# A change to a kernel

A Trainium2 kernel in raw Bass. Each change is traced through the code before it is run; then its result is given, and at the end why.

## The inputs

From the reference program:

~~~python
D_MODEL = 1024
BATCH = 1
SEQ = 256
DEPTH = 2
N_MIXERS = 2
N_A = (DEPTH + 1) // 2
N_B = DEPTH // 2
EPS = 1e-6
A_HEADS = 4
A_DQK = D_MODEL // 8
A_DV = D_MODEL // 4
A_CHUNK = 64
A_TOK = 2 * A_HEADS * A_DQK + 2 * A_HEADS * A_DV + 2 * A_HEADS
B_HEADS = 16
B_KV_HEADS = 2
B_GROUP = B_HEADS // B_KV_HEADS
B_HD = D_MODEL // 16
B_WINDOW = 128
B_BLOCK = 128
B_TOK = (B_HEADS + 2 * B_KV_HEADS) * B_HD
ROT_DIM = B_HD // 4
ROPE_THETA = 500000.0
N_MEM = 256
M_HEADS = 4
M_HD = D_MODEL // 8
M_Q = M_HEADS * M_HD
A_IN = A_TOK + M_Q
B_IN = B_TOK + M_Q
A_OUT = A_HEADS * A_DV + M_Q
B_OUT = B_HEADS * B_HD + M_Q
D_FF = 256 * ((8 * D_MODEL // 3 + 255) // 256)
HEAD_DIM = 64
BLOCK_Q = 128
NORM_EPS = 1e-6
MLA_HEADS = 8
MLA_Q_RANK = 256
MLA_KV_RANK = 128
MLA_NOPE = 64
MLA_ROPE = 32
MLA_V = 64
ROPE_BASE = 10000.0
DIFF_HEADS = 4
DIFF_QK = 64
DIFF_V = 2 * DIFF_QK
DIL_CONFIGS = ((128, 1), (512, 4), (2048, 16))
DIL_GROUPS = len(DIL_CONFIGS)
DIL_HEADS_PER_GROUP = 4
def setup_inputs(seed=0):
    out = dict(first_inputs(seed))
    for name, value in second_inputs(seed + 1).items():
        if name != "x":
            out[name + "_2"] = value
    return out
def setup_inputs(seed=0):
    import zlib
    import numpy as np
    out = dict(_drawn_inputs(seed))
    spreads = {}
    factors = {'mem_norm_g': 7.283,
     'xa_q_norm_g': 8.0,
     'xa_k_norm_g': 8.0,
     'a_h_norm_g': 2.908,
     'b_q_norm_g': 8.0,
     'b_k_norm_g': 8.0,
     'b_sinks': 38.272,
     'ev_cq_g_2': 5.752,
     'ev_ckv_g_2': 3.177,
     'ev_lam_k2_2': 34.456,
     'ffn_conv_b_2': 5.046,
     'ev_lam_q1_2': 8.0,
     'ev_lam_k1_2': 8.0,
     'ev_subln_g_2': 8.0,
     'ev_post_g_2': 3.341,
     'od_pre_g_2': 3.13,
     'od_post_g_2': 3.967,
     'ffn_post_g_2': 2.774}
    for name, (base, spread) in spreads.items():
        noise = np.random.default_rng([zlib.crc32(name.encode()), seed]).standard_normal(out[name].shape)
        drawn = base * np.exp(spread * noise) if base else spread * noise
        out[name] = __import__('jax').numpy.asarray(drawn.astype(out[name].dtype))
    for name, factor in factors.items():
        out[name] = (out[name] * factor).astype(out[name].dtype)
    return out
~~~

## The kernel

This version passes the check below. Parts that the changes do not touch are left out, as marked.

~~~python
from contextlib import ExitStack
import numpy as np
import concourse.bass as bass
from concourse import mybir
F32 = mybir.dt.float32
F32R = mybir.dt.float32r
I32 = mybir.dt.int32
ALU = mybir.AluOpType
ACT = mybir.ActivationFunctionType
AX = mybir.AxisListType.X
P = 128
D = 1024
T = 256
KD = D // P
# ... lines 15 to 22 left out
STAGE_UNITS = [
    ("mem", [16] * 4),
    ("ffn1_0", FFN_UNITS), ("mix_a", [16] * 14 + [12] * KD), ("ffn2_0", FFN_UNITS),
# ... lines 26 to 29 left out
OUT_TILES = {12: 1, 8: 1, 4: 2}
LATE_SCALED = ("mix_a", "ffn2_0", "ffn1_1", "mix_b", "ffn2_1", "mix_e", "mix_o")
# ... lines 32 to 37 left out
NORMS = ["mem", "ffn1_0", "mix_a", "ffn2_0", "ffn1_1", "mix_b", "ffn2_1",
# ... lines 39 to 41 left out
def split_below(split, c, cnt, upto):
    while cnt.split < min(upto, c.units):
        split(c, cnt.split, None)
        cnt.split += 1
def split_hi(c, u, turn):
# ... lines 47 to 50 left out
    if u >= SPLIT:
        c.act.wait_ge(c.unit_done, u - SPLIT + 1 + step)
    for s in (slice(0, n // 2), slice(n // 2, n)):
        c.act.activation(c.whi[:, slot, s], c.wraw[:, raw, s], ACT.Copy).then_inc(c.hi_ready, 1)
def split_lo(c, u, turn):
    step = 0 if turn is None else turn[0] * turn[1]
    raw, slot, n = u % RAW, u % SPLIT, SIZES[u]
    for half, s in enumerate((slice(0, n // 2), slice(n // 2, n))):
        c.dve.wait_ge(c.hi_ready, 2 * u + half + 1 + step * 2)
        last = c.dve.tensor_tensor(c.wlo[:, slot, s], c.wraw[:, raw, s], c.whi[:, slot, s].bitcast(F32), ALU.subtract)
    last.then_inc(c.lo_ready, 1)
def load_unit(c, u, turn):
    step = 0 if turn is None else turn[0] * turn[1]
    n = SIZES[u]
    if u >= RAW:
        c.sp.wait_ge(c.lo_ready, u - RAW + 1 + step)
    off = int(OFFSETS[u]) if turn is None else turn[0] * (turn[1] * n * P) + int(OFFSETS[u])
    src = c.stream[bass.ds(off, n * P)].rearrange("(p n) -> p n", p=P)
    c.sp.dma_start(c.wraw[:, u % RAW, 0:n], src).then_inc(c.raw_in[u % RAW], 16)
def load_stage(c, name, sizes):
    u, end = FIRST_UNIT[name], FIRST_UNIT[name] + len(sizes)
    while u < end:
# ... lines 73 to 76 left out
        if laps > 1:
            with c.sp.Fori(0, laps) as lap:
# ... lines 79 to 91 left out
        last = pe.matmul(out, a, b, start=start and i == 0, stop=stop and i == 2, skip_group_check=skip)
# ... lines 93 to 96 left out
def first_products_pe(c, cnt, bank, u, ready, late):
    for k in range(KD):
        if late and k == KD - 1:
            norm_sum_pe(c, cnt)
        c.pe.wait_ge(ready[0], ready[1] + k)
        for half in range(2):
            last = mm3(c.pe, bank[:, half * T:(half + 1) * T], *block(c, u, half * KD + k),
                       c.xhi[:, k, :], c.xlo[:, k, :], k == 0 and half == 0, k == KD - 1, skip=True)
    return last
def norm_sum_pe(c, cnt):
    cnt.sq += KD
    c.pe.wait_ge(c.sq_added, cnt.sq)
# ... lines 109 to 112 left out
    c.pe.matmul(c.ps_sum[:, 0:T], c.mean_d[:, :], c.acc[:, :], start=True, stop=True).then_inc(c.sum_done, 1)
    cnt.norm += 1
def act_step(c, cnt, ins):
    cnt.step += 1
    ins.then_inc(c.act_steps, 1)
    c.act.wait_ge(c.act_steps, cnt.step)
def logs_act(c):
    c.act.preload_act_table_set("natural_log_exp_and_others")
def inverse_root_act(c, cnt, dst, src):
    act_step(c, cnt, c.act.activation(dst, src, ACT.Ln, bias=c.eps[:, 0:1]))
    return c.act.activation(dst, dst, ACT.Exp, scale=-0.5)
def inverse_act(c, cnt):
    c.act.wait_ge(c.sum_done, cnt.norm + 1)
    inverse_root_act(c, cnt, c.inv[:, :], c.ps_sum[:, 0:T]).then_inc(c.inv_ready, 1)
    cnt.norm += 1
# ... lines 128 to 136 stand in the diff
        cnt.xn += 1
def normed_dve(c, cnt, src, gain):
    inverse_dve(c, cnt)
    for k in range(KD + 1):
        if k < KD:
            c.dve.scalar_tensor_tensor(c.xn[:, k, :], src[:, k, :], c.gains[:, gain + k:gain + k + 1],
                                       c.inv[:, :], ALU.mult, ALU.mult).then_inc(c.xn_ready, 1)
        if k:
            c.dve.wait_ge(c.xhi_ready, cnt.xn + k)
            c.dve.tensor_tensor(c.xlo[:, k - 1, :], c.xn[:, k - 1, :], c.xhi[:, k - 1, :].bitcast(F32),
                                ALU.subtract).then_inc(c.xlo_ready, 1)
    cnt.xn += KD
def tile(k, turn, tiles):
    return slice(k * T, (k + 1) * T) if turn is None else bass.ds(turn * (tiles * T) + k * T, T)
def ahead_hi_act(c, cnt, n, turn, step):
# ... lines 152 to 154 left out
def ahead_dve(c, gain, n, turn):
    s = tile(n, turn, 2)
    g = c.gains[:, gain + n:gain + n + 1] if turn is None else c.gains[:, bass.ds(turn * 2 + gain + n, 1)]
# ... lines 158 to 162 left out
def ffn_pe(c, cnt, name):
    pe, u0, g0 = c.pe, FIRST_UNIT[name], cnt.out
    late = name in LATE_SCALED
    if name != "ffn1_0" and not late:
        norm_sum_pe(c, cnt)
    def up(j, turn):
# ... lines 169 to 174 left out
        if j == 0:
            last = first_products_pe(c, cnt, bank, u, (c.xlo_ready, cnt.xn + 1), late)
        else:
            for half in range(2):
                for k in range(KD):
                    last = mm3(pe, bank[:, half * T:(half + 1) * T], *block(c, u, half * KD + k),
                               c.xhi[:, k, :], c.xlo[:, k, :], k == 0, k == KD - 1)
        last.then_inc(c.unit_done, 1)
# ... lines 183 to 193 left out
    def down(n, turn):
# ... lines 195 to 197 left out
        for half in range(2):
            u = u0 + 2 * n + half
            pe.wait_ge(c.lo_ready, u + 1 + step * 2)
            for i in range(NF // 2):
                k = half * (NF // 2) + i
# ... lines 203 to 206 left out
            last.then_inc(c.unit_done, 1)
    down(0, None)
    down(1, None)
    with pe.Fori(0, KD // 2 - 1) as lap:
        for n in range(2, 4):
            down(n, lap)
    cnt.out = g0 + KD
    cnt.xn += KD
    cnt.ffn += 1
def hidden_slice(turn, j):
    return slice(j * T, (j + 1) * T) if turn is None else bass.ds(turn * (4 * T) + j * T, T)
def tap(c, conv, j, side, which, turn):
    col = conv + (side * NF + j) * 4 + which
    return c.taps[:, col:col + 1] if turn is None else c.taps[:, bass.ds(turn * 16 + col, 1)]
def ffn_act(c, cnt, name, conv, after, ahead):
    act, u0, g0 = c.act, FIRST_UNIT[name], cnt.out
# ... lines 223 to 230 stand in the diff
        step = 0 if turn is None else turn * 4
        n = NF * cnt.ffn + j
        split_hi(c, u0 + j + 2, None if turn is None else (turn, 4))
        act.wait_ge(c.unit_done, u0 + j + 1 + step)
        act.activation(c.gate[:, j % 2, :], c.ps_gemm[:, (g0 + j) % 4, 0:T], ACT.Silu).then_inc(c.gate_ready, 1)
        act.wait_ge(c.bank_free, g0 + j + 1 + step)
        act.activation(c.hhi[:, hidden_slice(turn, j)], c.hid[:, j % 2, :], ACT.Copy).then_inc(c.hid_hi_ready, 1)
    def silu(j, step):
        if late:
            act.wait_ge(c.bank_free, g0 + j + 1 + step)
        else:
            act.wait_ge(c.conv_ready, NF * cnt.conv + j + 1 + step)
        act.activation(c.gate[:, j % 2, :], c.cv[:, j % 2, 0, :], ACT.Silu).then_inc(c.gate_ready, 1)
    def rounded(j, turn, step):
        act.wait_ge(c.hid_ready, NF * cnt.two + j + 1 + step)
        act.activation(c.hhi[:, hidden_slice(turn, j)], c.hid[:, j % 2, :], ACT.Copy).then_inc(c.hid_hi_ready, 1)
    def convolved(j, turn):
        step = 0 if turn is None else turn * 4
        split_hi(c, u0 + j + 2, None if turn is None else (turn, 4))
        if j:
            silu(j - 1, step)
        if not late:
            act.wait_ge(c.unit_done, u0 + j + 1 + step)
            if NF * cnt.two + j >= 2:
                act.wait_ge(c.hid_ready, NF * cnt.two + j - 1 + step)
        for side in range(0 if late else 2):
            act.activation(c.cv[:, j % 2, side, :], c.ps_gemm[:, (g0 + j) % 4, side * T:(side + 1) * T], ACT.Identity,
                           bias=tap(c, conv, j, side, 3, turn),
                           scale=tap(c, conv, j, side, 2, turn)).then_inc(c.tap_ready, 1)
        if j:
            rounded(j - 1, turn, step)
    if conv is None and not late:
# ... lines 263 to 267 left out
    else:
# ... lines 269 to 278 left out
        cnt.conv += not late
    logs_act(c)
    u0, g0 = u0 + NF, g0 + NF
    def output(n, turn):
        step = 0 if turn is None else turn * 2
        for half in range(1 if n == KD - 1 else 2):
            u = u0 + 2 * n + half + 2
            if u < c.units:
                split_hi(c, u, None if turn is None else (turn, 4))
        act.wait_ge(c.bank_free, g0 + n + 1 + step)
        if cnt.sq + n >= 2:
            act.wait_ge(c.sq_added, cnt.sq + n - 1 + step)
        act.activation(c.sq[:, n % 2, :], after[:, n * T:(n + 1) * T] if turn is None else
                       after[:, bass.ds(turn * (2 * T) + n * T, T)], ACT.Square).then_inc(c.sq_ready, 1)
        if ahead:
            ahead_hi_act(c, cnt, n, turn, step)
    with act.Fori(0, KD // 2 - 1) as lap:
        for n in range(2):
            output(n, lap)
    output(KD - 2, None)
    output(KD - 1, None)
    cnt.ffn += 1
    cnt.out += NF + KD
    cnt.sq += KD
    cnt.split = min(u0 + 2 * KD + 1, c.units)
    if ahead:
        cnt.xn += KD
    if conv is None:
        split_below(split_hi, c, cnt, u0 + 2 * KD + 2)
# ... lines 308 to 314 stand in the diff
        inverse_dve(c, cnt)
    def rest(j, turn):
        step = 0 if turn is None else turn * 4
        dve.wait_ge(c.hid_hi_ready, NF * cnt.ffn + j + 1 + step)
        s = hidden_slice(turn, j)
        dve.tensor_tensor(c.hlo[:, s], c.hid[:, j % 2, :], c.hhi[:, s].bitcast(F32),
                          ALU.subtract).then_inc(c.hid_lo_ready, 1)
    def gated(j, turn):
        step = 0 if turn is None else turn * 4
        split_lo(c, u0 + j + 2, None if turn is None else (turn, 4))
        dve.wait_ge(c.gate_ready, NF * cnt.ffn + j + 1 + step)
        dve.tensor_tensor(c.hid[:, j % 2, :], c.gate[:, j % 2, :], c.ps_gemm[:, (g0 + j) % 4, T:2 * T],
                          ALU.mult).then_inc(c.bank_free, 1)
        rest(j, turn)
    def gate(j, step):
        dve.wait_ge(c.gate_ready, NF * cnt.ffn + j + 1 + step)
        dve.tensor_tensor(c.hid[:, j % 2, :], c.gate[:, j % 2, :], c.cv[:, j % 2, 1, :], ALU.mult).then_inc(c.hid_ready, 1)
    def convolved(j, turn):
        step = 0 if turn is None else turn * 4
        m = NF * cnt.conv + j
        split_lo(c, u0 + j + 2, None if turn is None else (turn, 4))
# ... lines 336 to 338 left out
        if late:
            dve.wait_ge(c.unit_done, u0 + j + 1 + step)
# ... lines 341 to 344 left out
        for back in () if late else (1, 2):
            for side in range(2):
# ... lines 347 to 349 left out
                ins = dve.scalar_tensor_tensor(v, bank[:, side * T:(side + 1) * T - back],
                                               tap(c, conv, j, side, 2 - back, turn), v, ALU.mult, ALU.add)
# ... lines 352 to 355 left out
    if conv is None and not late:
        with dve.Fori(0, NF // 4) as lap:
            for j in range(4):
                gated(j, lap)
        for j in range(NF // 4 * 4, NF):
            gated(j, None)
    else:
        for j in range(4):
            convolved(j, None)
        with dve.Fori(0, NF // 4 - 1) as lap:
            for j in range(4, 8):
                convolved(j, lap)
        for j in range(NF // 4 * 4, NF):
            convolved(j, None)
        gate(NF - 1, 0)
        rest(NF - 1, None)
        cnt.conv += not late
# ... lines 373 to 379 stand in the diff
        dve.wait_ge(c.unit_done, u0 + 2 * n + 2 + step * 2)
        bank = c.ps_gemm[:, (g0 + n % 2) % 4, 0:T]
        s = slice(n * T, (n + 1) * T) if turn is None else bass.ds(turn * (2 * T) + n * T, T)
        if conv is None:
            ins = dve.scalar_tensor_tensor(c.x2[:, s], bank, 0.5, c.x2[:, s], ALU.mult, ALU.add)
        else:
            ins = dve.tensor_copy(c.xn2[:, s], bank)
        ins.then_inc(c.bank_free, 1)
        if ahead is not None:
            dve.wait_ge(c.bank_free, g0 + n + 1 + step)
            ahead_dve(c, ahead, n, turn)
        add_squares(c, cnt, n, n == 0 and turn is None, step)
        if ahead is not None:
            ahead_lo_dve(c, cnt, n, turn, step)
    output(0, None)
    output(1, None)
    with dve.Fori(0, KD // 2 - 2) as lap:
        for n in range(2, 4):
            output(n, lap)
    output(KD - 2, None)
    output(KD - 1, None)
# ... lines 401 to 407 stand in the diff
        split_below(split_lo, c, cnt, u0 + 2 * KD + 2)
def add_squares(c, cnt, n, first, step):
    c.dve.wait_ge(c.sq_ready, cnt.sq + n + 1 + step)
    if first:
        if cnt.norm:
            c.dve.wait_ge(c.sum_done, cnt.norm)
        ins = c.dve.tensor_copy(c.acc[:, :], c.sq[:, n % 2, :])
    else:
        c.dve.wait_ge(c.sq_added, cnt.sq + n + step)
        ins = c.dve.tensor_tensor(c.acc[:, :], c.acc[:, :], c.sq[:, n % 2, :], ALU.add)
    ins.then_inc(c.sq_added, 1)
def all_squares_act(c, cnt, src, written, value, step=1, ahead=False):
    for k in range(KD):
        c.act.wait_ge(written, value + step * k)
        if cnt.sq + k >= 2:
            c.act.wait_ge(c.sq_added, cnt.sq + k - 1)
        c.act.activation(c.sq[:, k % 2, :], src[:, k, :], ACT.Square).then_inc(c.sq_ready, 1)
        if ahead:
            ahead_hi_act(c, cnt, k, None, 0)
    cnt.sq += KD
    if ahead:
        cnt.xn += KD
def all_squares_dve(c, cnt):
    for k in range(KD):
# ... lines 432 to 437 stand in the diff
        if k < KD:
            c.dve.scalar_tensor_tensor(c.xn[:, k, :], c.xn[:, k, :], c.gains[:, gain + k:gain + k + 1],
                                       c.inv[:, :], ALU.mult, ALU.mult).then_inc(c.post_scaled, 1)
        if 0 < k <= KD:
            c.dve.wait_ge(c.post_scaled, KD * cnt.post + k)
            c.dve.tensor_tensor(c.x[:, k - 1, :], c.x[:, k - 1, :], c.xn[:, k - 1, :], ALU.add).then_inc(c.post_added, 1)
            if ahead is not None:
                c.dve.wait_ge(c.post_added, KD * cnt.post + k)
                ahead_dve(c, ahead, k - 1, None)
        if ahead is not None and 1 < k <= KD + 1:
            ahead_lo_dve(c, cnt, k - 2, None, 0)
        if k >= lag and cnt.post < 3:
            add_squares(c, cnt, k - lag, k == lag, 0)
    if ahead is not None:
        cnt.xn += KD
    split_below(split_lo, c, cnt, cnt.split + 1)
    cnt.post += 1
    cnt.sq += KD
def post_norm_act(c, cnt, ahead=False):
    inverse_act(c, cnt)
    if cnt.post == 3:
        return
    all_squares_act(c, cnt, c.x, c.post_added, KD * cnt.post + 1, ahead=ahead)
    split_below(split_hi, c, cnt, cnt.split + 1)
    cnt.post += 1
# ... lines 463 to 473 left out
def feature_tiles_pe(c, cnt, u, tiles, ks, x_hi, x_lo, ready=None, done=True, late=False):
    c.pe.wait_ge(c.lo_ready, u + 1)
    for t in range(tiles):
        if t % 2 == 0:
            bank = next_bank(c, cnt)
        if ready is not None and ks == KD:
            if t == 0:
                last = first_products_pe(c, cnt, bank, u, ready, late)
# ... lines 482 to 487 left out
    if done:
        last.then_inc(c.unit_done, 1)
def token_unit_pe(c, u, banks, width, ks, per, part, x_hi, x_lo, first_block=0):
    c.pe.wait_ge(c.lo_ready, u + 1)
    for tt in range(2):
        for j in range(per):
            k = part * per + j
# ... lines 495 to 498 left out
    last.then_inc(c.unit_done, 1)
def token_tiles_pe(c, cnt, u, units, width, ks, x_hi, x_lo, first_block=0):
    banks = [next_bank(c, cnt), next_bank(c, cnt)]
    for i in range(units):
        token_unit_pe(c, u + i, banks, width, ks, ks // units, i, x_hi, x_lo, first_block)
def split_for(split, c, cnt, u):
    split_below(split, c, cnt, u + 1 + SPLIT)
def take(c, cnt, u, dst, src_cols, scale=None, tt=None):
    split_for(split_lo, c, cnt, u)
    c.dve.wait_ge(c.unit_done, u + 1)
    src = bank_of(c, cnt.out)[:, src_cols] if not isinstance(src_cols, tuple) else src_cols[0](bank_of(c, cnt.out))
    if tt is not None:
        ins = c.dve.tensor_scalar(dst, src, c.inv_col[:, tt:tt + 1], None, ALU.mult)
    else:
        both = c.inv[:, :].unsqueeze(1).to_broadcast([P, 2, T])
        dst, src = (v.rearrange("p (k t) -> p k t", t=T) for v in (dst, src))
        if scale is None:
            ins = c.dve.tensor_tensor(dst, src, both, ALU.mult)
        else:
            ins = c.dve.scalar_tensor_tensor(dst, src, scale, both, ALU.mult, ALU.mult)
    ins.then_inc(c.bank_free, 1)
    cnt.out += 1
def copy_out(c, cnt, u, dst):
    split_for(split_lo, c, cnt, u)
    c.dve.wait_ge(c.unit_done, u + 1)
    c.dve.tensor_copy(dst, bank_of(c, cnt.out)).then_inc(c.bank_free, 1)
# ... lines 525 to 528 left out
        last = c.pe.transpose(c.ps_t[:, tt:tt + 1], c.inv[0:1, tt * P:(tt + 1) * P], c.ident[0:1, 0:1])
# ... lines 530 to 536 left out
def head_squares_act(c, cnt, src, ready, value):
# ... lines 538 to 540 left out
    c.act.activation(c.hsq[:, 0:src.shape[-1]], src, ACT.Square).then_inc(c.hn_sq, 1)
# ... lines 542 to 548 left out
def head_sum_pe(c, cnt, mean, width, parts=1):
# ... lines 550 to 554 left out
        last = c.pe.matmul(c.ps_sum[:, 0:width], mean[:, :], c.hsq[:, i * width:(i + 1) * width],
                           start=i == 0, stop=i == parts - 1)
# ... lines 557 to 569 left out
def prob_block(c, job, slot, b):
    if not job.differ:
        return c.ss[:, slot, b * P:(b + 1) * P]
    per = job.width // P
    h, k = divmod(b, per)
    return c.ss[:, slot, 2 * h * job.width + k * P:2 * h * job.width + (k + 1) * P]
def scores_pe(c, job, n, bank, part=None):
    half = -(-len(job.scores) // 2)
    maps = job.scores if part is None else job.scores[:half] if part == 0 else job.scores[half:]
# ... lines 579 to 587 left out
        last = c.pe.transpose(c.ps_t[:, b % 4 * P:(b % 4 + 1) * P], prob_block(c, job, n % 3, b), c.ident[:, :])
# ... lines 589 to 603 left out
        last = c.act.activation(e, e, ACT.Exp, bias=c.small[:, s, 16 + h:17 + h], accum_out=c.small[:, s, 32 + h:33 + h])
# ... lines 605 to 657 left out
def outputs_dve(c, cnt, job, n, bank):
# ... lines 659 to 666 left out
    else:
        c.dve.wait_ge(c.values_done, n + 1)
        dst, tiles = job.raw
        c.dve.tensor_copy(dst, bank[:, 0:tiles * P].rearrange("p (n t) -> p n t", t=P)).then_inc(c.values_taken, 1)
def attention_pe(c, cnt, jobs, after=None):
# ... lines 672 to 693 left out
def attention_act(c, cnt, jobs, after=None):
# ... lines 695 to 706 left out
def attention_dve(c, cnt, jobs, after=None):
# ... lines 708 to 731 left out
def query_gain_dve(c, cnt, gain):
    dve_step(c, cnt, c.dve.tensor_tensor(c.qk_gain[:, :], c.gains[:, gain:gain + 1], c.gains[:, gain + 1:gain + 2], ALU.mult))
# ... lines 734 to 742 left out
def project_pe(c, cnt, u0, ks, y_ready):
    c.pe.wait_ge(*y_ready)
    per = OUT_TILES[ks]
    for i in range(KD // per):
        feature_tiles_pe(c, cnt, u0 + i, per, ks, c.y_hi, c.y_lo)
def project_act(c, cnt, u0, ks, src, ahead=False):
    per = OUT_TILES[ks]
    wide = min(per, 2)
    for n in range(0, KD, wide):
        u = u0 + n // per
        split_below(split_hi, c, cnt, u + 3 if u < u0 + (KD - 1) // per else u + 2)
        cnt.out += 1
        for k in range(n, n + wide):
            c.act.wait_ge(c.bank_free, cnt.out)
            if cnt.sq >= 2:
                c.act.wait_ge(c.sq_added, cnt.sq - 1)
            c.act.activation(c.sq[:, k % 2, :], src[:, k, :], ACT.Square).then_inc(c.sq_ready, 1)
            cnt.sq += 1
            if ahead:
                ahead_hi_act(c, cnt, k, None, 0)
    if ahead:
        cnt.xn += KD
    if src is c.x:
        split_below(split_hi, c, cnt, u + 3)
def project_dve(c, cnt, u0, ks, post, ahead=None):
    per = OUT_TILES[ks]
# ... lines 769 to 775 stand in the diff
        if post:
            ins = c.dve.tensor_copy(c.xn2[:, s], bank)
        else:
            ins = c.dve.tensor_tensor(c.x2[:, s], c.x2[:, s], bank, ALU.add)
        ins.then_inc(c.bank_free, 1)
        cnt.out += 1
        for k in range(n, n + wide):
            if ahead is not None:
                c.dve.wait_ge(c.bank_free, cnt.out)
                ahead_dve(c, ahead, k, None)
            add_squares(c, cnt, k, k == 0, 0)
            if ahead is not None:
                ahead_lo_dve(c, cnt, k, None, 0)
    if not post:
        split_below(split_lo, c, cnt, u + 3)
    cnt.sq += KD
    if ahead is not None:
        cnt.xn += KD
def memory_pe(c, cnt):
    norm_sum_pe(c, cnt)
    feature_tiles_pe(c, cnt, 0, 2, KD, c.xhi, c.xlo, (c.xlo_ready, 1))
    cnt.xn += KD
    feature_tiles_pe(c, cnt, 1, 2, KD, c.xhi, c.xlo)
    banks = [next_bank(c, cnt), next_bank(c, cnt)]
    token_unit_pe(c, 2, banks, 4 * P, KD, KD // 2, 0, c.xhi, c.xlo)
    norm_sum_pe(c, cnt)
# ... lines 802 to 809 stand in the diff
    c.act.wait_ge(c.x_in, 16)
# ... lines 811 to 820 stand in the diff
    split_below(split_lo, c, cnt, 3)
    c.dve.wait_ge(c.x_in, 16)
# ... lines 823 to 828 stand in the diff
def mix_a_pe(c, cnt, a):
    pe, u0 = c.pe, FIRST_UNIT["mix_a"]
    for i in range(6):
        feature_tiles_pe(c, cnt, u0 + i, 2, KD, c.xhi, c.xlo, (c.xlo_ready, cnt.xn + 1) if i == 0 else None, late=True)
        if i == 1:
            inverse_columns_pe(c, cnt)
        if 1 <= i <= 4:
            head_sum_pe(c, cnt, c.mean_128, 2 * T)
    cnt.xn += KD
    gates = next_bank(c, cnt)
    for side in range(2):
        for k in range(KD):
            last = pe.matmul(gates[0:4, side * T:(side + 1) * T], c.w_gate[:, k, 4 * side:4 * side + 4], c.xn[:, k, :],
                             start=k == 0, stop=k == KD - 1)
    last.then_inc(c.gates_done, 1)
# ... lines 844 to 863 left out
    for h in range(A_HEADS):
        last = pe.matmul(c.ps_s[:, h * T:(h + 1) * T], c.one_row[0:4, h, :], a.neg_m[0:4, :], start=True, stop=True)
# ... lines 866 to 887 left out
        last = pe.matmul(bank[:, h * P:(h + 1) * P], a.k[:, h, P:T], a.q[:, h, P:T], start=True, stop=True)
# ... lines 889 to 909 left out
def mix_a_act(c, cnt, a):
    act, u0 = c.act, FIRST_UNIT["mix_a"]
    inverse_act(c, cnt)
    act.dma_start(a.norm_gain, c.dram["a_norm"].to_broadcast([P, D])).then_inc(c.a_gain_in, 16)
    g0 = cnt.out
    for i in range(6):
        split_for(split_hi, c, cnt, u0 + i)
# ... lines 917 to 920 left out
        elif i < 4:
# ... lines 922 to 928 left out
    def unit(i):
        split_for(split_hi, c, cnt, u0 + 6 + i)
    def output_gates(chunk):
        act.wait_ge(c.inv_columns, cnt.columns)
        for tt in range(2):
            act.wait_ge(c.unit_done, u0 + 12 + 2 * chunk)
# ... lines 935 to 962 left out
    for tt in range(2):
        for h in range(A_HEADS):
# ... lines 965 to 968 left out
            act.activation(c.hsq[:, i % 2 * A_V:(i % 2 + 1) * A_V], bank_of(c, cnt.out)[:, 0:A_V], ACT.Square,
# ... lines 970 to 980 left out
def mix_a_dve(c, cnt, a, gain):
    dve, u0 = c.dve, FIRST_UNIT["mix_a"]
    inverse_dve(c, cnt)
    for i in range(6):
        dst, scale = ((c.mq, None), (a.q, P ** -0.5), (a.k, None))[i // 2]
        take(c, cnt, u0 + i, pair(dst, i % 2), slice(0, 2 * T), scale)
        if i == 0:
            query_gain_dve(c, cnt, c.g_xa[0])
        elif i < 3:
# ... lines 990 to 992 left out
        elif i < 5:
# ... lines 994 to 1001 left out
    dve_step(c, cnt, dve.tensor_scalar(a.gi[0:4, :], a.gi[0:4, :], c.gate_bias[0:4, 0:1], None, ALU.add))
    dve_step(c, cnt, dve.tensor_scalar(a.z[0:4, :], a.z[0:4, :], c.gate_bias[0:4, 1:2], None, ALU.add))
# ... lines 1004 to 1024 left out
    def unit(i):
        split_for(split_lo, c, cnt, u0 + 6 + i)
# ... lines 1027 to 1043 left out
        last = dve.tensor_scalar(a.w0[:, h, :], c.ps_s[:, h * T:(h + 1) * T], a.g_col[:, h:h + 1], 0.0, ALU.add, ALU.min)
    for h in range(A_HEADS):
        last = dve.tensor_scalar(a.w1[:, h, :], c.ps_s[:, h * T + P:(h + 1) * T], a.g_col[:, 4 + h:5 + h], 0.0,
                                 ALU.add, ALU.min)
# ... lines 1048 to 1100 left out
def space_b(c):
# ... lines 1102 to 1104 left out
    b.gain = rows.take(B_GROUPS * B_HD)
    b.qk = [room.take(B_GROUPS * B_HD).rearrange("p (h d) -> p h d", d=B_HD) for _ in range(2)]
    b.sq = rows.take(B_GROUPS * B_HD)
# ... lines 1108 to 1114 left out
    b.freq, b.half = room.take(B_ROT), room.take(2 * B_ROT)
# ... lines 1116 to 1136 left out
def mix_b_pe(c, cnt, b):
    pe, u0 = c.pe, FIRST_UNIT["mix_b"]
    for i in range(2):
        feature_tiles_pe(c, cnt, u0 + i, 2, KD, c.xhi, c.xlo, (c.xlo_ready, cnt.xn + 1) if i == 0 else None, late=True)
# ... lines 1141 to 1185 left out
def mix_b_act(c, cnt, b):
    act, u0 = c.act, FIRST_UNIT["mix_b"]
    inverse_act(c, cnt)
    for dst, src in ((b.gain, c.dram["b_gain"].to_broadcast([P, B_GROUPS * B_HD])), (b.mask, c.dram["b_mask"]),
                     (b.sinks, c.dram["b_sinks"].to_broadcast([P, 16])), (b.freq, c.dram["b_freq"].to_broadcast([P, B_ROT])),
                     (b.pos_raw, c.dram["positions"])):
        act.dma_start(dst, src).then_inc(c.b_in, 16)
    g0 = cnt.out
    jobs, n = memory_jobs(c), cnt.job
    def squares(tt):
# ... lines 1196 to 1198 left out
        act.activation(b.sq, b.qk[tt].rearrange("p h d -> p (h d)"), ACT.Square).then_inc(c.b_squares_ready, 1)
# ... lines 1200 to 1202 left out
    for i in range(2):
        split_for(split_hi, c, cnt, u0 + i)
# ... lines 1205 to 1207 left out
    split_for(split_hi, c, cnt, u0 + 2)
    head_inverse_act(c, cnt, 2 * T)
    split_for(split_hi, c, cnt, u0 + 3)
    act.wait_ge(c.b_angles_ready, 1)
    act.activation(b.sin[:, :], b.angle[:, :], ACT.Sin).then_inc(c.b_sines_ready, 1)
    act.activation(b.cos[:, :], b.half[:, :], ACT.Sin).then_inc(c.b_sines_ready, 1)
    logs_act(c)
    exps_act(c, jobs[0], n)
    split_for(split_hi, c, cnt, u0 + 4)
    exps_act(c, jobs[1], n + 1)
    split_for(split_hi, c, cnt, u0 + 5)
    turned_act(c, cnt, jobs[0], n, 0)
    split_below(split_hi, c, cnt, u0 + 8)
# ... lines 1221 to 1242 left out
    attention_act(c, cnt, window_jobs(c, b), lambda i: split_for(split_hi, c, cnt, u0 + 6))
    project_act(c, cnt, u0 + 7, 12, c.x, True)
def mix_b_dve(c, cnt, b, gain):
    dve, u0 = c.dve, FIRST_UNIT["mix_b"]
# ... lines 1247 to 1257 left out
    split_for(split_lo, c, cnt, u0 + 2)
# ... lines 1259 to 1268 left out
    dve_step(c, cnt, dve.tensor_scalar(b.half, b.angle, np.pi / 2, None, ALU.add))
    dve_step(c, cnt, dve.tensor_scalar(b.turns, b.half, np.pi, -TWO_PI, ALU.is_gt, ALU.mult))
    dve_step(c, cnt, dve.tensor_tensor(b.half, b.half, b.turns, ALU.add))
    dve_step(c, cnt, dve.tensor_scalar(b.half, b.half, 3.1415925, -3.1415925, ALU.min, ALU.max))
# ... lines 1273 to 1276 left out
    split_for(split_lo, c, cnt, u0 + 4)
# ... lines 1278 to 1281 left out
    split_below(split_lo, c, cnt, u0 + 8)
    for tt in range(2):
        dve.wait_ge(c.unit_done, u0 + 7)
# ... lines 1285 to 1291 left out
    for tt in range(2):
        x = b.qk[tt]
        dve.wait_ge(c.b_squares_ready, tt + 1)
        dve_step(c, cnt, dve.tensor_reduce(b.ss, b.sq.rearrange("p (h d) -> p h d", d=B_HD), AX, ALU.add))
# ... lines 1296 to 1298 left out
        dve_step(c, cnt, dve.tensor_tensor(x, x, b.gain.rearrange("p (h d) -> p h d", d=B_HD), ALU.mult))
        x1, x2 = x[:, :, 0:B_ROT], x[:, :, B_ROT:2 * B_ROT]
        cos, sin = (t[:, tt * B_ROT:(tt + 1) * B_ROT].unsqueeze(1).to_broadcast([P, B_GROUPS, B_ROT]) for t in (b.cos, b.sin))
        for dst, v, table in ((b.r[0], x1, cos), (b.r[1], x2, sin), (b.r[2], x2, cos), (b.r[3], x1, sin)):
            last = dve.tensor_tensor(dst, v, table, ALU.mult)
# ... lines 1304 to 1308 left out
    attention_dve(c, cnt, window_jobs(c, b), lambda i: split_for(split_lo, c, cnt, u0 + 6))
# ... lines 1310 to 1380 left out
def mix_e_pe(c, cnt, e):
    pe, u0 = c.pe, FIRST_UNIT["mix_e"]
    for i in range(7):
        feature_tiles_pe(c, cnt, u0 + i, 2 if i < 6 else 1, KD, c.xhi, c.xlo, (c.xlo_ready, cnt.xn + 1) if i == 0 else None, late=True)
# ... lines 1385 to 1388 left out
        elif i == 3:
# ... lines 1390 to 1411 left out
def mix_e_act(c, cnt, e):
    act, u0 = c.act, FIRST_UNIT["mix_e"]
    inverse_act(c, cnt)
    for dst, name in ((e.cos, "e_cos"), (e.sin, "e_sin"), (e.mask, "e_mask"), (e.alibi, "e_alibi"),
                      (e.lam[0:64, :], "e_lam")):
        act.dma_start(dst, c.dram[name]).then_inc(c.e_tables_in, 16)
# ... lines 1418 to 1421 left out
    split_for(split_hi, c, cnt, u0 + 1)
    head_squares_act(c, cnt, e.latent[:, 0:2, :].rearrange("p k t -> p (k t)"), c.bank_free, g0 + 1)
    split_for(split_hi, c, cnt, u0 + 2)
    head_inverse_act(c, cnt, T)
    head_squares_act(c, cnt, e.latent[:, 2, :], c.bank_free, g0 + 2)
    split_for(split_hi, c, cnt, u0 + 3)
# ... lines 1428 to 1430 left out
    split_for(split_hi, c, cnt, u0 + 4)
    latent_hi(2)
    split_below(split_hi, c, cnt, u0 + 12)
# ... lines 1434 to 1437 left out
    def after(i):
        split_for(split_hi, c, cnt, u0 + 10)
# ... lines 1440 to 1448 left out
def mix_e_dve(c, cnt, e, gain):
    dve, u0 = c.dve, FIRST_UNIT["mix_e"]
    inverse_dve(c, cnt)
    halves = (slice(0, B_HD), 0), (slice(B_HD, P), 1)
    def copies(u, pieces, late=True):
        split_below(split_lo, c, cnt, min(u + 3, u0 + 12))
        dve.wait_ge(c.unit_done, u + 1)
        bank = bank_of(c, cnt.out)
        for dst, rows, cols in pieces:
            src = bank[rows, cols]
            if not late:
                last = dve.tensor_copy(dst, src)
            elif cols == both:
                last = dve.tensor_tensor(dst.rearrange("p (k t) -> p k t", t=T), src.rearrange("p (k t) -> p k t", t=T),
                                         c.inv[rows, :].unsqueeze(1).to_broadcast([P, 2, T]), ALU.mult)
            else:
                last = dve.tensor_tensor(dst, src, c.inv[rows, :], ALU.mult)
# ... lines 1466 to 1511 left out
    for dst, table in ((e.qr, e.cos), (e.qs, e.sin)):
        bank = bank_of(c, cnt.out).rearrange("p (k t) -> p k t", t=T)
        dve.tensor_tensor(dst, bank, table.unsqueeze(1).to_broadcast([P, 2, T]), ALU.mult).then_inc(c.bank_free, 1)
# ... lines 1515 to 1526 left out
    def after(i):
        split_for(split_lo, c, cnt, u0 + 10)
# ... lines 1529 to 1569 left out
def mix_o_pe(c, cnt, o):
    pe, u0, g0 = c.pe, FIRST_UNIT["mix_o"], cnt.out
    for i in range(8):
        feature_tiles_pe(c, cnt, u0 + i, 2, KD, c.xhi, c.xlo, (c.xlo_ready, cnt.xn + 1) if i == 0 else None, late=True)
# ... lines 1574 to 1596 left out
    last = pe.matmul(bank, c.s_gt_t[:, :], k1.rearrange("p h t -> p (h t)"), start=True, stop=True)
# ... lines 1598 to 1609 left out
        last = pe.matmul(bank[rows, a + P:a + T], o.v[:, 1, v], a1[:, j, :], start=False, stop=True)
# ... lines 1611 to 1614 left out
def mix_o_act(c, cnt, o):
    act, u0, g0 = c.act, FIRST_UNIT["mix_o"], cnt.out
    inverse_act(c, cnt)
    for dst, name in ((o.bias0, "o_bias0"), (o.bias1, "o_bias1")):
        act.dma_start(dst, c.dram[name]).then_inc(c.o_tables_in, 16)
    split_for(split_hi, c, cnt, u0 + 3)
    act.wait_ge(c.o_abs_ready, 1)
    act_step(c, cnt, act.activation(o.arg, o.arg, ACT.Exp, scale=-1.0))
    split_for(split_hi, c, cnt, u0 + 4)
    act.activation(o.arg, o.arg, ACT.Ln, bias=1.0).then_inc(c.o_soft_ready, 1)
    split_for(split_hi, c, cnt, u0 + 8)
    act.wait_ge(c.bank_free, g0 + 14)
    act.activation(o.arg, o.arg, ACT.Exp).then_inc(c.o_exp_ready, 1)
    split_below(split_hi, c, cnt, u0 + 13)
# ... lines 1629 to 1632 left out
    attention_act(c, cnt, dilated_jobs(c, o), lambda i: split_for(split_hi, c, cnt, u0 + 11))
    project_act(c, cnt, u0 + 12, 4, c.xn)
def mix_o_dve(c, cnt, o, gain):
    dve, u0 = c.dve, FIRST_UNIT["mix_o"]
# ... lines 1637 to 1642 left out
    def keys(i, dst, h):
        split_for(split_lo, c, cnt, u0 + i)
        dve.wait_ge(c.unit_done, u0 + i + 1)
        bank = bank_of(c, cnt.out)
        for r in range(2):
            rows = slice(r * B_HD, (r + 1) * B_HD)
            last = dve.tensor_tensor(dst[rows, h + r:h + 4:2, :], bank[rows, :].rearrange("p (k t) -> p k t", t=T),
# ... lines 1650 to 1652 left out
    def values(chunk):
        split_below(split_lo, c, cnt, u0 + 11 + 2 * chunk)
        dve.wait_ge(c.unit_done, u0 + 10 + 2 * chunk)
# ... lines 1656 to 1698 left out
    attention_dve(c, cnt, dilated_jobs(c, o), lambda i: split_for(split_lo, c, cnt, u0 + 11))
# ... lines 1700 to 1724 left out
class Counts:
    def __init__(self):
        self.split = self.out = self.norm = self.sq = self.xn = self.ffn = self.two = self.conv = self.post = 0
        self.hn = self.hi = self.job = self.turn = self.yh = self.mem = self.step = self.columns = 0
# ... lines 1729 to 1759 left out
def build(nc, h):
    ctx = ExitStack()
    with ctx:
# ... lines 1763 to 1788 left out
        c.one_row, c.w_gate = cube(sb("one_row", 4 * P), P), cube(sb("w_gate", KD * 8), 8)
        c.inv_col = sb("inv_col", 2)
        c.gate_bias, c.eps = sb("gate_bias", 2), sb("eps", 1)
        c.acc, c.inv, c.sq = sb("acc", T), sb("inv", T), cube(sb("sq", 2 * T), T)
        c.hsq, c.hinv, c.small = sb("hsq", 2 * T), sb("hinv", 2 * T), cube(sb("small", 3 * 64), 64)
        c.qk_gain, c.neg_lambda = sb("qk_gain", 1), sb("neg_lambda", 1)
        c.work = sb("work", 4096)
        c.gate, c.hid = (c.work[:, i * 2 * T:(i + 1) * 2 * T].rearrange("p (a b) -> p a b", b=T) for i in range(2))
        c.cv = c.work[:, 4 * T:8 * T].rearrange("p (s a b) -> p s a b", s=2, b=T)
        c.ss, c.pt = c.work[:, 0:3 * 1024].rearrange("p (a b) -> p a b", b=1024), c.work[:, 3 * 1024:4 * 1024]
        c.room = sb("room", ROOM)
        c.mem = c.room[:, 0:KD * T].rearrange("p (a b) -> p a b", b=T)
        c.mem_y = 8
        ps_gemm = ctx.enter_context(nc.psum_tensor("ps_gemm", [P, 4 * BANK], F32))
        c.ps_gemm = cube(ps_gemm, BANK)
        c.ps_s = ctx.enter_context(nc.psum_tensor("ps_s", [P, 2 * BANK], F32))
        c.score_banks = c.ps_s, ps_gemm[:, 2 * BANK:4 * BANK]
        c.ps_t = ctx.enter_context(nc.psum_tensor("ps_t", [P, BANK], F32))
        c.ps_sum = ctx.enter_context(nc.psum_tensor("ps_sum", [P, BANK], F32))
        def sem(name):
            return ctx.enter_context(nc.semaphore(name))
        c.first_in = sem("first_in")
        c.const_in = sem("const_in")
        c.x_in = sem("x_in")
        c.mem_in = sem("mem_in")
        c.out_stored = sem("out_stored")
        c.unit_done = sem("unit_done")
        c.hi_ready = sem("hi_ready")
        c.lo_ready = sem("lo_ready")
        c.bank_free = sem("bank_free")
        c.sq_ready = sem("sq_ready")
        c.sq_added = sem("sq_added")
        c.sum_done = sem("sum_done")
        c.inv_ready = sem("inv_ready")
        c.inv_turned = sem("inv_turned")
        c.inv_columns = sem("inv_columns")
        c.zeroed = sem("zeroed")
        c.xn_ready = sem("xn_ready")
        c.xhi_ready = sem("xhi_ready")
        c.xlo_ready = sem("xlo_ready")
        c.post_scaled = sem("post_scaled")
        c.post_added = sem("post_added")
        c.gate_ready = sem("gate_ready")
# ... lines 1832 to 1907 left out
        gain = c.gain_of = {n: i * KD for i, n in enumerate(NORMS)}
        first = {"gains": c.gains, "mean_d": c.mean_d, "eps": c.eps}
        constants = {"mean_128": c.mean_128, "mean_256": c.mean_256, "taps": c.taps, "ident": c.ident, "s_le_t": c.s_le_t,
                     "s_gt_t": c.s_gt_t, "s_lt_t": c.s_lt_t, "ones": c.ones}
        c.constants = 16 * (len(constants) + 3)
        mix = mixers(c)
        views = {n: m[3](c) for n, m in mix.items()}
        order = [n for n, _ in STAGE_UNITS]
        stages = order
        following = dict(zip(order, order[1:] + [None]))
        stages = order if STOP is None else order[:order.index(STOP) + 1]
        c.stopped = sem("stopped")
        c.units = sum(len(s) for n, s in STAGE_UNITS if n in stages)
        block_ = ctx.enter_context(nc.Block())
        @block_.gpsimd
        def _(pool):
            c.pool = pool
            if "mix_e" in stages:
             zero_keys(c, "mix_e", (views["mix_e"].kr, views["mix_e"].dk, views["mix_e"].kn))
            if "mix_o" in stages:
             zero_keys(c, "mix_o", (views["mix_o"].sk, views["mix_o"].k))
# ... lines 1929 to 1936 stand in the diff
            for name in stages[1:]:
                load_stage(c, name, dict(STAGE_UNITS)[name])
            if STOP is not None:
                sp.wait_ge(c.stopped, 1)
            if STOP is None:
             sp.wait_ge(c.post_added, 4 * KD)
            sp.dma_start(h["out"], c.x).then_inc(c.out_stored, 16)
            sp.wait_ge(c.out_stored, 16)
        def conv_of(name):
            return int(name[-1]) * 2 * NF * 4 if name.startswith("conv") else None
        @block_.tensor
        def _(pe):
            c.pe, cnt = pe, Counts()
            pe.wait_ge(c.first_in, 16 * len(first))
            for name in stages:
                if name == "mem":
                    memory_pe(c, cnt)
                elif name in mix:
                    mix[name][0](c, cnt, views[name])
                    if name in ("mix_e", "mix_o"):
                        norm_sum_pe(c, cnt)
                else:
                    ffn_pe(c, cnt, name)
                    if name.startswith("conv"):
                        norm_sum_pe(c, cnt)
        @block_.scalar
        def _(act):
            c.act, cnt = act, Counts()
            for name, dst in first.items():
                act.dma_start(dst[:, :], h[name]).then_inc(c.first_in, 16)
            for name, dst in constants.items():
                act.dma_start(dst[:, :], h[name]).then_inc(c.const_in, 16)
            act.dma_start(c.w_gate[:, :, :], h["w_gate"]).then_inc(c.const_in, 16)
            act.dma_start(c.one_row[0:4, :, :], h["one_row"]).then_inc(c.const_in, 16)
            act.dma_start(c.gate_bias[0:4, :], h["gate_bias"]).then_inc(c.const_in, 16)
            logs_act(c)
            act.wait_ge(c.first_in, 16 * len(first))
            for name in stages:
                if name == "mem":
                    memory_act(c, cnt)
                    act.wait_ge(c.const_in, c.constants)
                elif name in mix:
                    mix[name][1](c, cnt, views[name])
                    if name in ("mix_e", "mix_o"):
                        post_norm_act(c, cnt)
                else:
                    conv = conv_of(name)
                    ffn_act(c, cnt, name, conv, c.x2 if conv is None else c.xn2,
                            conv is None and following[name] in LATE_SCALED)
                    if conv is not None:
                        post_norm_act(c, cnt, following[name] in LATE_SCALED)
        @block_.vector
        def _(dve):
            c.dve, cnt = dve, Counts()
# ... lines 1991 to 1997 stand in the diff
                    if name in ("mix_e", "mix_o"):
                        post_norm_dve(c, cnt, gain[name + "_post"])
                else:
                    ahead = gain[following[name]] if following[name] in LATE_SCALED else None
                    conv = conv_of(name)
                    ffn_dve(c, cnt, name, conv, c.x, gain[name], ahead if conv is None else None)
                    if conv is not None:
                        post_norm_dve(c, cnt, gain[name + "_post"], ahead)
            if STOP is not None:
                dve.tensor_copy(c.qk_gain[:, :], c.eps[:, :]).then_inc(c.stopped, 1)
def columns(w, cols):
    ks, n = w.shape[0] // P, len(cols) // P
    return w[:, cols].reshape(ks, P, n, P).transpose(1, 2, 0, 3)
def tiles(w, cols, per):
    b = columns(w, cols)
    return [b[:, i:i + per].reshape(P, -1) for i in range(0, b.shape[1], per)]
def rows(w, cols, width, per):
    ks = w.shape[0] // P
    out = []
    for i in range(0, len(cols), width):
        b = w[:, cols[i:i + width]].reshape(ks, P, width).transpose(1, 0, 2)
        out += [b[:, k:k + per].reshape(P, -1) for k in range(0, ks, per)]
# ... lines 2020 to 2027 left out
def pair_heads(first, count, width):
    half = count // 2
    return np.concatenate([first + width * i + np.arange(width) for j in range(half) for i in (j, j + half)])
def column_tile(v):
    return v.reshape(-1, P).T
def pack(i):
    units = []
    w = i["mem_w_kv"]
    units += tiles(w, np.arange(512), 2) + rows(w, np.arange(512, 1024), 512, 4)
    units += ffn_units(i["ffn1_w_in"][0], i["ffn1_w_out"][0])
    w = i["a_w_in"][0]
    tok = 3080
    units += tiles(w, np.r_[tok:tok + 512, 0:1024], 2) + rows(w, np.arange(1024, 3072), 512, 4)
    units += out_units(i["a_w_out"][0])
    units += ffn_units(i["ffn2_w_in"][0], i["ffn2_w_out"][0])
    units += ffn_units(i["ffn1_w_in"][1], i["ffn1_w_out"][1])
    w = i["b_w_in"][0]
    heads = pair_heads(0, 16, 64)
    units += tiles(w, np.arange(1280, 1792), 2) + rows(w, heads, 512, 4) + rows(w, np.arange(1024, 1280), 256, 8)
    units += out_units(i["b_w_out"][0][np.r_[heads, 1024:1536]])
    units += ffn_units(i["ffn2_w_in"][1], i["ffn2_w_out"][1])
# ... lines 2049 to 2051 left out
    units += tiles(w, cols[:12 * P], 2) + tiles(w, cols[12 * P:], 1) + rows(w, np.arange(1440, 1952), 512, 4)
    q = 96 * np.arange(8)[:, None]
    cols = np.r_[(q + np.arange(64)).ravel(), (q + 64 + np.arange(32)).ravel(), (q + 64 + turn).ravel()]
    units += tiles(i["ev_w_uq_2"][0], cols, 8)
    kv = 128 * np.arange(8)[:, None]
    w = i["ev_w_ukv_2"][0]
    units += [np.concatenate([w[:, (kv + np.arange(64)).ravel()], w[:, (kv + 64 + np.arange(64)).ravel()]], axis=1)]
    units += out_units(i["ev_w_out_2"][0])
    units += ffn_units(i["ffn_w_up_2"][0], i["ffn_w_down_2"][0])
    w = i["od_w_in_2"][0]
    units += tiles(w, np.r_[2304:2816, 0:1536], 2) + rows(w, np.r_[1536:2304, 2816:3072], 512, 4)
    units += out_units(i["od_w_out_2"][0])
    units += ffn_units(i["ffn_w_up_2"][1], i["ffn_w_down_2"][1])
    assert [u.shape[1] for u in units] == SIZES
    out = {"stream": np.concatenate([np.ascontiguousarray(u).reshape(-1) for u in units])}
# ... lines 2067 to 2074 left out
    out["w_gate"] = i["a_w_in"][0][:, 3072:3080].reshape(KD, P, 8).transpose(1, 0, 2)
    out["gate_bias"] = i["a_gate_b"][0].reshape(2, 4).T
    out["a_norm"] = i["a_h_norm_g"]
    out["x"] = i["x"][0].reshape(T, KD, P).transpose(2, 1, 0)
    out["mem"] = i["mem"][0].reshape(T, KD, P).transpose(2, 1, 0)
# ... lines 2080 to 2089 left out
    out["one_row"] = np.repeat(np.eye(4)[:, :, None], P, axis=2)
    out.update(tables(i))
    return {k: np.ascontiguousarray(v if v.dtype.kind in "iu" else v.astype(np.float32)) for k, v in out.items()}
def kernel(**inputs):
# ... lines 2094 to 2096 left out
    packed = pack({k: np.asarray(v) for k, v in inputs.items()})
    handles = {k: nc.dram_tensor(f"in_{k}_dram", v.shape, mybir.dt.from_np(v.dtype), kind="ExternalInput").ap()
               for k, v in packed.items()}
    handles["out"] = nc.dram_tensor("out_dram", (P, KD, T), F32, kind="ExternalOutput").ap()
    build(nc, handles)
    r = run_bass_kernel_spmd(nc, [{f"in_{k}_dram": v for k, v in packed.items()}], core_ids=[0])
    return np.asarray(r.results[0]["out_dram"]).transpose(2, 1, 0).reshape(1, T, D)
~~~

## The check

Each version is built for the chip and then run in the instruction-level simulator with its race detector on. The run must end, and the outputs must be finite and agree with the reference within bounds. A version can fail by a data race, a semaphore race, a deadlock, NaN or inf, wrong values, a read of memory that it has not written, or a refusal by the build. The simulator fills memory that was never written with NaN and refuses most reads of bytes that still belong to an earlier tile. The race detector takes semaphore waits and drains, with what follows from them, as order. Queue order serves between TensorE's matmuls and transposes, except in the row-tile case below; on another engine it does not order a compute instruction's write after an earlier compute instruction's read, whatever the distance. It also counts as data races, when nothing orders them, two engines on one PSUM bank and 32-partition quadrant, reads included; two matmuls from different row tiles of one tiling mode into one bank and quadrant; and two Pool instructions in which different Q7 cores both read or both write the same 16 partitions, the cores being counted from each operand's start partition. A wait on an engine's compute instruction covers its earlier compute instructions. Most reads of SBUF or PSUM bytes last written under another tensor's name are refused, padding included.

## Change 1, to the kernel above

~~~diff
--- before.py
+++ after.py
@@ -128,9 +128,10 @@
 def inverse_dve(c, cnt):
     cnt.norm += 1
     c.dve.wait_ge(c.inv_ready, cnt.norm)
-def normed_act(c, cnt, inverse=True):
-    if inverse:
-        inverse_act(c, cnt)
+def normed_act(c, cnt):
+    inverse_act(c, cnt)
+    rounded_act(c, cnt)
+def rounded_act(c, cnt):
     for k in range(KD):
         c.act.wait_ge(c.xn_ready, cnt.xn + 1)
         c.act.activation(c.xhi[:, k, :], c.xn[:, k, :], ACT.Copy).then_inc(c.xhi_ready, 1)
@@ -223,8 +224,8 @@
     late = name in LATE_SCALED
     if late:
         inverse_act(c, cnt)
-    else:
-        normed_act(c, cnt, name != "ffn1_0")
+    elif name != "ffn1_0":
+        normed_act(c, cnt)
     split_below(split_hi, c, cnt, u0 + 2)
     act.preload_act_table(ACT.Silu)
     def gated(j, turn):
@@ -308,7 +309,7 @@
 def ffn_dve(c, cnt, name, conv, src, gain, ahead):
     dve, u0, g0 = c.dve, FIRST_UNIT[name], cnt.out
     late = name in LATE_SCALED
-    if not late:
+    if not late and name != "ffn1_0":
         normed_dve(c, cnt, src, gain)
     split_below(split_lo, c, cnt, u0 + 2)
     if late:
@@ -373,7 +374,7 @@
     u0, g0 = u0 + NF, g0 + NF
     def output(n, turn):
         step = 0 if turn is None else turn * 2
-        for half in range(1 if n == KD - 1 else 2):
+        for half in range(2 if n < KD - 1 else 1 if conv is None else 0):
             u = u0 + 2 * n + half + 2
             if u < c.units:
                 split_lo(c, u, None if turn is None else (turn, 4))
@@ -401,7 +402,7 @@
     cnt.ffn += 1
     cnt.out += NF + KD
     cnt.sq += KD
-    cnt.split = min(u0 + 2 * KD + 1, c.units)
+    cnt.split = min(u0 + 2 * KD + (conv is None), c.units)
     if ahead:
         cnt.xn += KD
     if conv is None:
@@ -432,6 +433,7 @@
         add_squares(c, cnt, k, k == 0, 0)
     cnt.sq += KD
 def post_norm_dve(c, cnt, gain, ahead=None):
+    split_below(split_lo, c, cnt, cnt.split + 1)
     inverse_dve(c, cnt)
     lag = 3
     for k in range(KD + lag):
@@ -769,7 +771,8 @@
     wide = min(per, 2)
     for n in range(0, KD, wide):
         u = u0 + n // per
-        split_below(split_lo, c, cnt, u + 3 if u < u0 + (KD - 1) // per else u + 2)
+        last = u0 + (KD - 1) // per
+        split_below(split_lo, c, cnt, min(u + 3, last + 1) if post else u + 3 if u < last else u + 2)
         c.dve.wait_ge(c.unit_done, u + 1)
         bank = bank_of(c, cnt.out)[:, 0:wide * T]
         s = slice(n * T, (n + wide) * T)
@@ -802,8 +805,7 @@
     token_unit_pe(c, 3, banks, 4 * P, KD, KD // 2, 1, c.xhi, c.xlo)
     c.pe.wait_ge(c.const_in, c.constants)
 def memory_act(c, cnt):
-    c.act.wait_ge(c.mem_in, 16)
-    all_squares_act(c, cnt, c.mem, c.mem_in, 16, 0)
+    all_squares_act(c, cnt, c.mem, c.mem_in, 16, 16)
     split_below(split_hi, c, cnt, 1)
     normed_act(c, cnt)
     split_below(split_hi, c, cnt, 3)
@@ -811,10 +813,12 @@
     all_squares_act(c, cnt, c.x, c.x_in, 16, 0)
     split_below(split_hi, c, cnt, 4)
     inverse_act(c, cnt)
-    split_for(split_hi, c, cnt, 3)
+    split_below(split_hi, c, cnt, 5)
+    c.act.wait_ge(c.unit_done, 4)
+    rounded_act(c, cnt)
+    split_below(split_hi, c, cnt, 6)
     cnt.out += 4
-    c.act.wait_ge(c.unit_done, 4)
-def memory_dve(c, cnt, gain):
+def memory_dve(c, cnt, gain, x_gain):
     all_squares_dve(c, cnt)
     split_below(split_lo, c, cnt, 1)
     normed_dve(c, cnt, c.mem, gain)
@@ -823,6 +827,8 @@
     all_squares_dve(c, cnt)
     for i in range(2):
         copy_out(c, cnt, i, pair(c.mem_k, i))
+    split_below(split_lo, c, cnt, 5)
+    normed_dve(c, cnt, c.x, x_gain)
     for mt in range(2):
         copy_out(c, cnt, 3, c.mem_v[:, mt, :])
 A_HEADS, A_V = 4, 256
@@ -1929,8 +1935,10 @@
         @block_.sync
         def _(sp):
             c.sp = sp
-            sp.dma_start(c.mem, h["mem"]).then_inc(c.mem_in, 16)
+            for k in range(KD):
+                sp.dma_start(c.mem[:, k, :], h["mem"][:, k, :]).then_inc(c.mem_in, 16)
             load_unit(c, 0, None)
+            sp.wait_ge(c.mem_in, 16 * KD)
             sp.dma_start(c.x, h["x"]).then_inc(c.x_in, 16)
             for u in range(1, len(dict(STAGE_UNITS)["mem"])):
                 load_unit(c, u, None)
@@ -1991,7 +1999,7 @@
             dve.wait_ge(c.first_in, 16 * len(first))
             for name in stages:
                 if name == "mem":
-                    memory_dve(c, cnt, gain["mem"])
+                    memory_dve(c, cnt, gain["mem"], gain["ffn1_0"])
                     dve.wait_ge(c.const_in, c.constants)
                 elif name in mix:
                     mix[name][2](c, cnt, views[name], gain[name])
~~~

### Trace

1. Hunks, in order.
   - `normed_act` is split into `inverse_act` plus `rounded_act` (xn, xhi, `xn_ready`, `xhi_ready`).
   - `ffn_act` calls `normed_act` only when the stage is not late and not `ffn1_0`.
   - `ffn_dve` skips `normed_dve` for `ffn1_0`.
   - `ffn_dve.output`: with conv, the last tile no longer splits a unit (wlo, `lo_ready`).
   - The `cnt.split` closing value follows: `u0 + 2 * KD` with conv, one more without.
   - `post_norm_dve` begins with one split.
   - `project_dve` with `post` caps the split at `last + 1`.
   - `memory_act`: the single wait on `mem_in` becomes waits at 16, 32, ..., 128.
   - `memory_act` tail: splits to 5, waits `unit_done` 4, rounds x, splits to 6.
   - `memory_dve`: gains `x_gain`, a split to 5 and `normed_dve` for x.
   - Sync queue: eight DMAs of `c.mem[:, k, :]`, all incrementing `mem_in`, then a wait at 128 before the x load.
   - The vector block passes `gain["ffn1_0"]`.

2. Norm and xn counts. Is any increment lost? Before, DVE ran `normed_dve` for x in `ffn_dve`. Now it runs once in `memory_dve`, adding 1 to `cnt.norm` and 8 to `cnt.xn`. ACT still runs `inverse_act` twice in the memory stage, and `rounded_act` twice. PE adds KD in `memory_pe`, and `ffn_pe` waits `c.xlo_ready, cnt.xn + 1` = 9. DVE's second `normed_dve` brings `xlo_ready` from 8 to 16. The counts agree.

3. Can the new xhi and xlo overwrite the memory activations while PE reads them? PE units 0 to 3 read `c.xhi`, `c.xlo`. ACT executes `c.act.wait_ge(c.unit_done, 4)` before `rounded_act`, so all four units are finished. DVE writes xlo only after `c.dve.wait_ge(c.xhi_ready, cnt.xn + k)`, here 9 at first, which only an activation after that wait can supply. The xn overwrite comes after DVE already waited `xhi_ready` 8, which covers ACT's reads of the old xn. Closed.

4. Does the moved x norm form a cycle? The splitting constant is in left-out lines. The old `split_for(split_hi, c, cnt, 3)` reached `4 + SPLIT`, and the first `gated(0)` unconditionally splits u0 + 2 = 6, so 4 + SPLIT is 6 and SPLIT is 2. ACT unit 4 waits `unit_done` 3 and unit 5 waits 4. PE unit 2 (third unit) precedes the second `norm_sum_pe`, whose square sums DVE adds before its copies. Unit 3 needs `lo_ready` 4, which `copy_out(1)` gives through `split_for` to 4. The DVE split of unit 4 needs `hi_ready` 10, given by ACT after `inverse_act`. ACT then waits `unit_done` 4, which does not depend on the later `copy_out(3)`: the four units use four banks. DVE's `copy_out(3)` then asks for split 6, unit 5, `hi_ready` 12, given after `rounded_act`. That rounding needs only DVE's `xn_ready`, issued earlier. No cycle.

5. Tail splits with conv. For n = 6 the last split is u0 + 2·6 + 1 + 2 = u0 + 15. For n = 7 there is none, so `cnt.split = u0 + 16` is the next unit. `post_norm_dve` then splits u0 + 16 when it exists. ACT did that high half in `output(KD - 1, None)` before the post norm's inverse, so DVE's wait is met. The split at the end of `post_norm_dve` takes u0 + 17, matching ACT's count of u0 + 17. Units beyond `c.units` are cut by `min`. Closed.

6. `project_dve` with post: the cap is `last + 1`, where the old end was `u + 2` = last + 2. The new first line of `post_norm_dve` restores the missing unit. ACT made its high part in `project_act`, ahead of the squares that the norm needs. No wait is orphaned.

7. The split memory load. Writers:
   `for k in range(KD): sp.dma_start(c.mem[:, k, :], h["mem"][:, k, :]).then_inc(c.mem_in, 16)`.
   There is no wait between them, so eight DMAs can be in flight on one semaphore. Readers: `all_squares_act(c, cnt, c.mem, c.mem_in, 16, 16)` waits `written, value + step * k`:
   - k = 0: 16, reads `mem[:, 0, :]`
   - k = 3: 64, reads `mem[:, 3, :]`
   - k = 7: 128, reads `mem[:, 7, :]`

   Does 16 mean that DMA 0 has landed? The maximum possible value is 128, and 16 can be gathered from any of the eight DMAs. The Trainium skill's DMA page states that completion is not first-in first-out per issuing engine. It also says that two in-flight DMAs sharing a semaphore let "wait ≥ 16·(k+1)" pass before DMA k has landed, because a later DMA's engine increments fill the count. Each slice has 128 partitions, so each is spread over 16 engines, and a fast engine can post for DMA 1 while a slow one still owes DMA 0.

8. Could something else order these? `add_squares` and `sq_added` pace ACT and DVE only; the sync engine does not wait on them. For k = 2 the `sq_added` wait says nothing about `mem_in`. Only the wait at 128 is unambiguous, since it needs every increment. The waits at 16 to 112 can each be met by different sets of increments. ACT's Square of `c.mem[:, 0, :]` is then also unordered against DMA 0's write.

9. Other readers of mem. DVE's `normed_dve(c, cnt, c.mem, gain)` follows the inverse, which follows ACT's k = 7 wait at 128, so it is ordered. The x load follows `sp.wait_ge(c.mem_in, 16 * KD)`, also exact, and x_in has a single DMA. Constants use totals (`16 * len(first)`), and raw loads use `c.raw_in[u % RAW]` per slot, so they do not share the weakness.

10. Gains for x: `gain["ffn1_0"]` indexes `c.gains`, loaded under `first_in`, which the vector block waits for at its start. Operands keep the same shapes. Nothing here stops the build.

11. Weighing. The split bookkeeping and the moved x norm hold. The fault met first is at ACT's first activation of the memory stage: the wait `mem_in` ≥ 16 while eight DMAs increment the same semaphore. It stands on every schedule as an ambiguous wait, whereas stale data under it is only possible. The forecast is a semaphore race; the unordered read of `c.mem[:, 0, :]` is its second face.

Verdict before the run: it fails with a semaphore race (chance of passing: 6 in 100).

### Result

The version failed with a semaphore race.

~~~text
SemaphoreRace: Activation (I-9712) waits for semaphore $103 mem_in >= 16, which can be met by SP (I-71) (incremented it to 16) and also by SP (I-78) (incremented it to 128): on hardware the wait may pass after either.
~~~

## Trying a fix

Step 7 found this fault: Activation's wait for `mem_in` >= 16 (I-9712) is the k = 0 wait, while SP's I-71 and I-78 are the first and eighth slice loads, reaching 16 and 128. The repair gives each slice its own semaphore, keeping all eight loads in flight.

~~~diff
--- before.py
+++ after.py
@@ -420,5 +420,5 @@
 def all_squares_act(c, cnt, src, written, value, step=1, ahead=False):
     for k in range(KD):
-        c.act.wait_ge(written, value + step * k)
+        c.act.wait_ge(written[k] if isinstance(written, list) else written, value + step * k)
         if cnt.sq + k >= 2:
             c.act.wait_ge(c.sq_added, cnt.sq + k - 1)
@@ -806,5 +806,5 @@
     c.pe.wait_ge(c.const_in, c.constants)
 def memory_act(c, cnt):
-    all_squares_act(c, cnt, c.mem, c.mem_in, 16, 16)
+    all_squares_act(c, cnt, c.mem, c.mem_in, 16, 0)
     split_below(split_hi, c, cnt, 1)
     normed_act(c, cnt)
@@ -1817,5 +1817,5 @@
         c.const_in = sem("const_in")
         c.x_in = sem("x_in")
-        c.mem_in = sem("mem_in")
+        c.mem_in = [sem(f"mem_in_{k}") for k in range(KD)]
         c.out_stored = sem("out_stored")
         c.unit_done = sem("unit_done")
@@ -1937,7 +1937,8 @@
             c.sp = sp
             for k in range(KD):
-                sp.dma_start(c.mem[:, k, :], h["mem"][:, k, :]).then_inc(c.mem_in, 16)
+                sp.dma_start(c.mem[:, k, :], h["mem"][:, k, :]).then_inc(c.mem_in[k], 16)
             load_unit(c, 0, None)
-            sp.wait_ge(c.mem_in, 16 * KD)
+            for k in range(KD):
+                sp.wait_ge(c.mem_in[k], 16)
             sp.dma_start(c.x, h["x"]).then_inc(c.x_in, 16)
             for u in range(1, len(dict(STAGE_UNITS)["mem"])):
~~~

Each slice semaphore receives one DMA's 16, so every wait for 16 has one meaning and orders its Square after that slice's write. The x load waits for all eight. Seven more semaphores are needed; the left-out declarations are likely to leave room. A hidden use of `mem_in` or a fault elsewhere in the split bookkeeping could still appear, but the printed counts agree, so a pass is likelier. Chance of passing: 83 in 100.

The patched version passed the check.

The pass confirms that one semaphore per slice cures the fault under the checker; the patched version was not run on a chip. The eight loads stay in flight, each Square follows its own slice, and the x load still waits for all eight, as the change set out. The price is seven more semaphores. That the left-out declarations leave room for them, and hold no other use of `mem_in`, was a guess which the build and run bear out. The rest of the change passed along with the patch, not tested alone.

## Why change 1 failed

The deciding rule: a wait for at least a count is ambiguous when an increment that it does not count is ordered neither after the wait nor after the increments that it counts, and can fill the count before all of those have landed. For the wait at 16, the seven later slice loads are ordered after neither. In the kernel before the change, one load raised `mem_in` by 16, so every wait had one source.

A chip could read stale data too. The Trainium skill's DMA page says completion is not FIFO per issuing engine, and reports stale reads on trn2 when two DMAs in flight shared a semaphore. Whether stale squares would appear here was not tried on a chip.

The trace in hindsight. The forecast was right, and step 7 decided it. Step 1 is false in "the single wait on `mem_in`": the old code had one explicit wait plus eight in the loop, nine, all at 16. The slip changed nothing. Step 4 inferred that SPLIT is 2 from printed calls, because its definition is left out; those calls show only that it is at most 2. Step 8 is false in "pace ACT and DVE only": `norm_sum_pe` waits for `sq_added` on PE too. The sync engine still does not wait on it, so the conclusion of step 8 stands. The second face that steps 8 and 11 name, the Square of `c.mem[:, 0, :]` unordered against its load, is gone in the patched version, where that load has its own semaphore. The message settles only the wait at 16; the waits at 32 to 112 rest on the same reasoning. The patched version leaves the split bookkeeping and the moved norm of steps 2 to 6 as the change made them, so its pass supports those steps under the checker.

To carry over. When one DMA is cut into several, check whether any wait below the total shares a semaphore with other DMAs in flight. Either give such a wait a semaphore that only the loads it counts raise, or order the loads that it does not count after the wait or after the completion of those that it counts.
